# A change to a kernel

A Trainium2 kernel in Tile for eight cores. Each change is traced through the code before it is run; then its result is given, and at the end why.

## The inputs

From the reference program:

~~~python
D_MODEL = 1024
BATCH = 1
SEQ = 512
DEPTH = 1
LRU_WIDTH = 512
LRU_BLOCKS = 8
LRU_BLOCK_DIM = LRU_WIDTH // LRU_BLOCKS
LRU_CONV = 4
LRU_C = 8.0
N_HEADS = 8
HEAD_DIM = 64
ATT_WIDTH = N_HEADS * HEAD_DIM
MIX_WIDTH = LRU_WIDTH + ATT_WIDTH
IN_WIDTH = 2 * LRU_WIDTH + 3 * ATT_WIDTH
MOBA_BLOCK = 256
MOBA_TOPK = 3
Q_CHUNK = 32
D_FF = 3072
FFN_CONV = 3
PLE_DIM = 256
EPS = 1e-6
NEG = -1e30
kernel_name = "hymba_rglru_moba_convffn_ple"
_drawn_inputs = setup_float32
def setup_float32(seed: int = 0) -> dict:
    key = jax.random.key(0)
    ks = jax.random.split(key, 24)
    f32 = jnp.float32
    def nrm(k, shape, scale):
        return jax.random.normal(k, shape, f32) * scale
    def gain(k, shape):
        return 1.0 + 0.05 * jax.random.normal(k, shape, f32)
    u = jax.random.uniform(ks[9], (DEPTH, LRU_WIDTH), f32, 0.9, 0.999)
    a0 = u ** (1.0 / LRU_C)
    lru_lambda = jnp.log(a0) - jnp.log1p(-a0)
    return {
        "x": nrm(ks[0], (BATCH, SEQ, D_MODEL), 1.0),
        "p": nrm(ks[1], (DEPTH, BATCH, SEQ, PLE_DIM), 1.0),
        "ln_mix": gain(ks[2], (DEPTH, D_MODEL)),
        "w_in": nrm(ks[3], (DEPTH, D_MODEL, IN_WIDTH), D_MODEL ** -0.5),
        "conv_w": nrm(ks[4], (DEPTH, LRU_CONV, LRU_WIDTH), LRU_CONV ** -0.5),
        "conv_b": nrm(ks[5], (DEPTH, LRU_WIDTH), 0.01),
        "gate_a_w": nrm(ks[6], (DEPTH, LRU_BLOCKS, LRU_BLOCK_DIM, LRU_BLOCK_DIM), LRU_BLOCK_DIM ** -0.5),
        "gate_a_b": nrm(ks[7], (DEPTH, LRU_WIDTH), 0.01),
        "gate_x_w": nrm(ks[8], (DEPTH, LRU_BLOCKS, LRU_BLOCK_DIM, LRU_BLOCK_DIM), LRU_BLOCK_DIM ** -0.5),
        "gate_x_b": nrm(ks[10], (DEPTH, LRU_WIDTH), 0.01),
        "lru_lambda": lru_lambda,
        "q_gain": gain(ks[11], (DEPTH, HEAD_DIM)),
        "k_gain": gain(ks[12], (DEPTH, HEAD_DIM)),
        "w_out": nrm(ks[13], (DEPTH, MIX_WIDTH, D_MODEL), MIX_WIDTH ** -0.5),
        "ln_ffn": gain(ks[14], (DEPTH, D_MODEL)),
        "w_up": nrm(ks[15], (DEPTH, D_MODEL, 2 * D_FF), D_MODEL ** -0.5),
        "ffn_conv_w": nrm(ks[16], (DEPTH, FFN_CONV, D_FF), FFN_CONV ** -0.5),
        "ffn_conv_b": nrm(ks[17], (DEPTH, D_FF), 0.01),
        "w_down": nrm(ks[18], (DEPTH, D_FF, D_MODEL), D_FF ** -0.5),
        "ln_ple": gain(ks[19], (DEPTH, D_MODEL)),
        "w_ple_gate": nrm(ks[20], (DEPTH, D_MODEL, D_MODEL), D_MODEL ** -0.5),
        "w_ple_proj": nrm(ks[21], (DEPTH, PLE_DIM, D_MODEL), PLE_DIM ** -0.5),
    }
def setup_float32(seed=0):
    import zlib
    import numpy as np
    out = dict(_drawn_inputs(seed))
    spreads = {}
    factors = {'gate_a_b': 64.0,
     'gate_x_b': 60.922,
     'q_gain': 6.474,
     'k_gain': 7.162,
     'ffn_conv_b': 8.0,
     'ln_ple': 7.356,
     'conv_b': 2.798}
    for name, (base, spread) in spreads.items():
        noise = np.random.default_rng([zlib.crc32(name.encode()), seed]).standard_normal(out[name].shape)
        drawn = base * np.exp(spread * noise) if base else spread * noise
        out[name] = __import__('jax').numpy.asarray(drawn.astype(out[name].dtype))
    for name, factor in factors.items():
        out[name] = (out[name] * factor).astype(out[name].dtype)
    return out
def setup_inputs():
    return {k: jnp.asarray(v).astype(jnp.bfloat16) for k, v in setup_float32(0).items()}
~~~

## The kernel

This version passes the check below.

~~~python
import numpy as np
from concourse import mybir
import concourse.bass as bass
from concourse.libnrt import PhysicalAddress
from concourse.replica_groups import get_dma_mask_from_physical, logical_to_physical_core_id
A = mybir.ActivationFunctionType
O = mybir.AluOpType
BF = mybir.dt.bfloat16
HF = mybir.dt.float16
F32 = mybir.dt.float32
AX = mybir.AxisListType
ET = mybir.EngineType
ALL = ("core_a", "core_b", "hbm")
GROUPS = [list(range(8))]
EPS = 1e-6
NEG = -1e30
def input_shard_spec():
    return {
        "p": (None, None, ALL, None),
        "conv_w": (None, None, ALL),
        "conv_b": (None, ALL),
        "gate_a_w": (None, ALL, None, None),
        "gate_a_b": (None, ALL),
        "gate_x_w": (None, ALL, None, None),
        "gate_x_b": (None, ALL),
        "lru_lambda": (None, ALL),
        "ffn_conv_w": (None, None, ALL),
        "ffn_conv_b": (None, ALL),
        "w_down": (None, ALL, None),
    }
def kernel(tc, ins, outs):
    nc = tc.nc
    pid = nc.sync.partition_id()
    pida = nc.gpsimd.partition_id()
    with tc.sbuf_pool(name="sb", bufs=1) as sb, tc.psum_pool(name="ps", bufs=1) as pp:
        with tc.manual_schedule(engines={ET.PE, ET.Activation, ET.DVE, ET.Pool, ET.SP}):
            body(tc, ins, outs, sb, pp, pid, pida)
def body(tc, ins, outs, sb, pp, pid, pida):
    nc = tc.nc
    V, S, G, T, SP = nc.vector, nc.scalar, nc.gpsimd, nc.tensor, nc.sync
    out = outs[0]
    sync = mybir.DependencyInfo(mybir.DependencyClass.Sync, mybir.DependencyReason.SCHED_ONLY)
    def st(shape, dt, name, **kw):
        return sb.tile(shape, dt, name=name, **kw)
    def wk(name, dt=F32):
        return pp.tile([128, 512 if dt == F32 else 1024], dt, name=name, tag="wk", bufs=7)
    def after(ins_, dep):
        tc.add_manual_dep(ins_.ins, dep.ins.name, sync, reason="pace")
    x = ins["x"][0]
    xT = st([128, 8, 512], BF, "xT")
    wi = st([128, 8, 5, 64], BF, "wi")
    wsrc = ins["w_in"][0].rearrange("(k p) (g n) -> p k g n", p=128, g=5)
    for h in (0, 1):
        SP.dma_start_transpose(out=xT[:, 4 * h:4 * h + 4, :], in_=x[:, h * 512:(h + 1) * 512])
    grow = st([8, 128], BF, "grow")
    prow = st([28, 128], BF, "prow")
    pr = st([64, 140], BF, "pr")
    S.preload_act_table_set("natural_log_exp_and_others")
    ident = st([128, 128], BF, "ident")
    G.dma_start(out=grow[:], in_=ins["ln_mix"][0].rearrange("(k p) -> k p", p=128))
    G.memset(ident[:], 0.0)
    G.affine_select(out=ident[:], in_=ident[:], compare_op=O.not_equal, fill=1.0, base=0,
                    pattern=[[-1, 128]], channel_multiplier=1)
    for k in range(4):
        G.dma_start(out=wi[:, k, 0:4, :], in_=wsrc[:, k, 0:4, bass.ds(pida * 64, 64)])
    S.dma_start(out=pr[:, 134:138], in_=ins["conv_w"][0].rearrange("j c -> c j"))
    S.dma_start(out=pr[:, 0:64], in_=ins["gate_a_w"][0, 0])
    S.dma_start(out=pr[:, 64:128], in_=ins["gate_x_w"][0, 0])
    for e, c, name in ((S, 131, "lru_lambda"), (S, 130, "conv_b"), (G, 128, "gate_a_b"), (G, 129, "gate_x_b"),
                       (G, 132, "q_gain"), (G, 133, "k_gain")):
        e.dma_start(out=pr[:, c:c + 1], in_=ins[name][0].unsqueeze(1))
    for k in range(4, 8):
        SP.dma_start(out=wi[:, k, 0:4, :], in_=wsrc[:, k, 0:4, bass.ds(pid * 64, 64)])
    SP.dma_start(out=wi[:, :, 4, :], in_=wsrc[:, :, 4, bass.ds(pid * 64, 64)])
    one1 = st([128, 1], BF, "one1")
    V.memset(one1[:], 1.0 / 128)
    zt = st([128, 512], BF, "zt")
    V.memset(zt[:], 0.0)
    mhalf = st([128, 1], F32, "mhalf")
    V.memset(mhalf[:], -0.5)
    blk = st([128, 128], BF, "blk")
    V.memset(blk[:], 0.0)
    V.memset(blk[0:64, 0:64], 1.0 / 64)
    V.memset(blk[64:128, 64:128], 1.0 / 64)
    onesd = st([128, 128], BF, "onesd")
    V.memset(onesd[:], 1.0 / 1024)
    onesb = st([128, 128], BF, "onesb")
    V.memset(onesb[:], 1.0)
    epst = st([128, 1], F32, "epst")
    V.memset(epst[:], EPS)
    tiny = st([128, 1], F32, "tiny")
    V.memset(tiny[:], 1e-18)
    lnhalf = st([128, 1], F32, "lnhalf")
    V.memset(lnhalf[:], float(0.5 * np.log(0.5)))
    gwr = st([128, 128], BF, "gwr")
    gwi = st([128, 128], BF, "gwi")
    V.memset(gwr[:], 0.0)
    V.memset(gwi[:], 0.0)
    dz = st([64, 4, 192], BF, "dz")
    V.memset(dz[:], 0.0)
    xl = st([64, 515], HF, "xl")
    V.memset(xl[:, 0:3], 0.0)
    qa = st([65, 512], HF, "qa")
    ka = st([65, 512], HF, "ka")
    V.memset(qa[64:65, :], 1.0)
    identh = st([128, 128], HF, "identh")
    V.tensor_copy(identh[:], ident[:])
    onesh = st([128, 128], HF, "onesh")
    V.memset(onesh[:], 1.0)
    vv = st([128, 4, 128], HF, "vv")
    G.memset(vv[:], 1.0)
    ii2 = st([64, 128], BF, "ii2")
    V.tensor_copy(ii2[:, 0:64], ident[0:64, 0:64])
    V.tensor_copy(ii2[:, 64:128], ident[0:64, 0:64])
    sl = 2.0 ** -np.arange(1, 9, dtype=np.float64)
    tab = (sl[:, None] * (np.arange(512)[None, :] - 256)).astype(np.float16)
    tabd = nc.inline_tensor(tab, name="alibi")
    SP.dma_start(out=ka[64:65, :], in_=tabd[bass.ds(pid, 1), :])
    wo = st([128, 8, 1024], BF, "wo")
    wou = ins["w_out"][0].rearrange("(h r p) n -> h p r n", h=2, p=64)
    for r in (0, 1):
        for h in (0, 1):
            SP.dma_start(out=wo[64 * h:64 * h + 64, 4 * r:4 * r + 4, :], in_=wou[h, :, 4 * r:4 * r + 4, :])
    xo = st([64, 1024], BF, "xo")
    SP.dma_start(out=xo[:], in_=x[bass.ds(pid * 64, 64), :])
    po_ = st([64, 256], BF, "po_")
    SP.dma_start(out=po_[:], in_=ins["p"][0, 0])
    SP.dma_start(out=prow[0:8], in_=ins["ln_ffn"][0].rearrange("(k p) -> k p", p=128))
    SP.dma_start(out=prow[8:16], in_=ins["ln_ple"][0].rearrange("(k p) -> k p", p=128))
    SP.dma_start(out=prow[16:25], in_=ins["ffn_conv_w"][0].rearrange("j (k p) -> (j k) p", p=128))
    SP.dma_start(out=prow[25:28], in_=ins["ffn_conv_b"][0].rearrange("(k p) -> k p", p=128))
    wu = st([128, 8, 2, 384], BF, "wu")
    wus = ins["w_up"][0].rearrange("(k p) (g n) -> p k g n", p=128, g=2)
    SP.dma_start(out=wu[:, :, 0, :], in_=wus[:, :, 0, bass.ds(pid * 384, 384)])
    def loadu(h):
        return SP.dma_start(out=wu[:, 4 * h:4 * h + 4, 1, :], in_=wus[:, 4 * h:4 * h + 4, 1, bass.ds(pid * 384, 384)])
    loadu(0)
    loadu(1)
    jt = pp.tile([128, 512], F32, name="jt", tag="jt", bufs=1)
    def warm(n):
        for _ in range(n):
            T.matmul(jt[:], zt[:, 0:128], zt[:], start=True, stop=True)
    rsx = st([128, 4], F32, "rsx")
    sqx = st([128, 8, 512], BF, "sqx")
    sqp = st([128, 5, 512], BF, "sqp")
    xg = st([128, 8, 512], HF, "xg")
    plg, pqk, pmx, pd = wk("plg"), wk("pqk"), wk("pmx"), wk("pd")
    gmix = st([128, 8], F32, "gmix")
    lx = st([128, 512], F32, "lx")
    rb = st([128, 512], F32, "rb")
    rbh = st([128, 512], BF, "rbh")
    rbl = st([128, 512], BF, "rbl")
    ex = st([128, 512], BF, "ex")
    warm(8)
    gp = wk("gp", BF)
    T.transpose(gp[:, 0:8], grow[:], ident[0:8, 0:8])
    V.tensor_copy(gmix[:], gp[:, 0:8])
    warm(2)
    def gainx(k):
        V.tensor_scalar(xg[:, k, :], xT[:, k, :], gmix[:, k:k + 1], None, op0=O.mult)
    def squarex(k):
        if k % 4 == 3:
            V.tensor_tensor(sqx[:, k, :], xT[:, k, :], xT[:, k, :], op=O.mult)
        else:
            S.square(sqx[:, k, :], xT[:, k, :])
    def proj(k):
        for dst, g in ((pqk, 2), (plg, 0)):
            T.matmul(dst[:], wi[:, k, g:g + 2, :].rearrange("p g n -> p (g n)"), xg[:, k, :],
                     start=(k == 0), stop=(k == 7))
    def pair(o, a, b):
        V.tensor_tensor(sqp[:, o, :], a, b, op=O.add)
    squarex(3)
    for k in range(4):
        gainx(k)
    for k in range(3):
        squarex(k)
    pair(0, sqx[:, 0, :], sqx[:, 1, :])
    pair(1, sqx[:, 2, :], sqx[:, 3, :])
    warm(5)
    proj(0)
    proj(1)
    proj(2)
    proj(3)
    T.matmul(pd[:, 0:138], ii2[:], pr[:, 0:138], start=True, stop=True)
    for k in range(4, 7):
        squarex(k)
    par = st([128, 10], F32, "par")
    S.copy(par[:], pd[:, 128:138])
    for h in (0, 64):
        S.copy(gwr[h:h + 64, h:h + 64], pd[h:h + 64, 0:64])
        S.copy(gwi[h:h + 64, h:h + 64], pd[h:h + 64, 64:128])
    for j in range(4):
        G.tensor_scalar(dz[:, j, 64:128], ident[0:64, 0:64], par[0:64, 6 + j:7 + j], None, op0=O.mult)
    squarex(7)
    pair(2, sqp[:, 0, :], sqp[:, 1, :])
    for k in range(4, 8):
        gainx(k)
    pair(3, sqx[:, 4, :], sqx[:, 5, :])
    pair(4, sqx[:, 6, :], sqx[:, 7, :])
    t0 = st([128, 4], F32, "t0")
    S.activation(t0[:, 0:1], par[:, 3:4], A.Abs)
    S.activation(t0[:, 1:2], t0[:, 0:1], A.Exp, scale=-1.0)
    S.activation(t0[:, 2:3], t0[:, 1:2], A.Ln, bias=1.0)
    A1 = st([128, 1], F32, "A1")
    nA1 = st([128, 1], F32, "nA1")
    G.tensor_scalar(t0[:, 3:4], par[:, 3:4], -1.0, 0.0, op0=O.mult, op1=O.max)
    G.tensor_tensor(A1[:], t0[:, 2:3], t0[:, 3:4], op=O.add)
    G.tensor_scalar(nA1[:], A1[:], 4.0, None, op0=O.mult)
    G.tensor_scalar(A1[:], A1[:], -4.0, None, op0=O.mult)
    gb2 = st([128, 2], F32, "gb2")
    G.tensor_scalar(gb2[:], par[:, 0:2], 0.5, None, op0=O.mult)
    gq = st([128, 1], F32, "gq")
    G.tensor_scalar(gq[0:64], par[0:64, 4:5], 0.125, None, op0=O.mult)
    proj(4)
    proj(5)
    for o in (2, 3, 4):
        T.matmul(pmx[:], onesd[:], sqp[:, o, :], start=(o == 2), stop=(o == 4))
    S.activation(lx[:], pmx[:], A.Ln, bias=epst[:])
    S.activation(rb[:], lx[:], A.Exp, scale=-0.5)
    V.tensor_scalar(ex[:], pmx[:], EPS, EPS * EPS, op0=O.mult, op1=O.add)
    G.tensor_copy(rbh[:], rb[:])
    G.tensor_tensor(rbl[:], rb[:], rbh[:], op=O.subtract)
    for k in range(6, 8):
        proj(k)
    sq = st([128, 512], BF, "sq")
    S.square(sq[:], pqk[:])
    pms = wk("pms")
    T.matmul(pms[:], ident[:], ex[:], start=True, stop=False)
    T.matmul(pms[:], blk[:], sq[:], start=False, stop=True)
    V.tensor_tensor(xl[:, 3:515], plg[0:64, :], rb[0:64, :], op=O.mult)
    gs = st([128, 256], F32, "gs")
    V.tensor_tensor(gs[0:64, :], plg[64:128, 0:256], rb[64:128, 0:256], op=O.mult)
    V.tensor_tensor(gs[64:128, :], plg[64:128, 256:512], rb[64:128, 256:512], op=O.mult)
    cmask = st([128, 128], BF, "cmask")
    G.memset(cmask[:], 0.0)
    G.affine_select(out=cmask[:], in_=cmask[:], compare_op=O.is_ge, fill=NEG, base=0,
                    pattern=[[-1, 128]], channel_multiplier=1)
    y = st([128, 512], BF, "y")
    ya = st([128, 8, 64], BF, "ya")
    wd = st([128, 3, 1024], BF, "wd")
    wds = ins["w_down"][0].rearrange("(j p) n -> p j n", p=128)
    wg = st([128, 8, 1024], BF, "wg")
    wgs = ins["w_ple_gate"][0].rearrange("(k p) n -> p k n", p=128)
    wp = st([128, 2, 1024], BF, "wp")
    chunks = [(wg[:, 2 * h:2 * h + 2, :], wgs[:, 2 * h:2 * h + 2, :]) for h in range(4)]
    chunks.insert(2, (wd[:], wds))
    chunks.insert(3, (wp[:], ins["w_ple_proj"][0].rearrange("(k p) n -> p k n", p=128)))
    chunks = chunks[::-1]
    def load(n, dep=None):
        for _ in range(n):
            if chunks:
                o, i = chunks.pop()
                d = SP.dma_start(out=o, in_=i)
                if dep is not None:
                    after(d, dep)
    with tc.collective(replica_groups=GROUPS, shared_outs=[ya[:]], sems=1) as cc:
        (r1,) = cc.sems
        rq = st([128, 512], F32, "rq")
        S.activation(rq[:], pms[:], A.Ln)
        S.activation(rq[:], rq[:], A.Exp, scale=-0.5)
        S.preload_act_table_set("gelu_apprx_tanh_and_others")
        pxc = wk("pxc")
        for j in range(4):
            for h in (0, 1):
                T.matmul(pxc[:, 0:256], dz[:, j, 64 - 64 * h:192 - 64 * h], xl[:, 256 * h + j:256 * h + j + 256],
                         start=(j == 0 and h == 0), stop=(j == 3 and h == 1))
        xc = st([128, 256], BF, "xc")
        V.tensor_scalar(xc[:], pxc[:, 0:256], par[:, 2:3], None, op0=O.add)
        V.scalar_tensor_tensor(qa[0:64, :], pqk[0:64, :], gq[0:64], rq[0:64, :], op0=O.mult, op1=O.mult)
        V.scalar_tensor_tensor(ka[0:64, :], pqk[64:128, :], par[64:128, 5:6], rq[64:128, :], op0=O.mult, op1=O.mult)
        nm = st([128, 4], F32, "nm")
        dgm = st([128, 4, 128], HF, "dgm")
        sc, P = {}, {}
        def score(i):
            n = (i + 1) * 128
            sc[i] = wk("sc")
            T.matmul(sc[i][:, 0:n], qa[0:65, i * 128:(i + 1) * 128], ka[0:65, 0:n], start=True, stop=False)
            T.matmul(sc[i][:, n - 128:n], ident[:], cmask[:], start=False, stop=True)
        def rowmax(i):
            n = (i + 1) * 128
            V.tensor_reduce(nm[:, i:i + 1], sc[i][:, 0:n], axis=AX.X, op=O.max, negate=True)
            V.tensor_scalar(dgm[:, i, :], ident[:], nm[:, i:i + 1], None, op0=O.mult)
        def scoret(j):
            n = (4 - j) * 128
            sc[4 + j] = wk("sct")
            T.matmul(sc[4 + j][:, 0:n], ka[0:65, j * 128:(j + 1) * 128], qa[0:65, j * 128:512], start=True, stop=False)
            T.matmul(sc[4 + j][:, 0:128], cmask[:], ident[:], start=False, stop=False)
            T.matmul(sc[4 + j][:, 0:n], onesh[:], dgm[:, j:4, :].rearrange("p i t -> p (i t)"), start=False, stop=True)
        def expo(j):
            n = (4 - j) * 128
            P[j] = st([128, 512], HF, f"P{j}")
            S.activation(P[j][:, 0:n], sc[4 + j][:, 0:n], A.Exp)
        def pvmul(j):
            T.matmul(po[:, j * 128:512], vv[:, j, :], P[j][:, 0:512 - j * 128], start=False, stop=(j == 0))
        thr = st([128, 256], F32, "thr")
        thi = st([128, 256], F32, "thi")
        tn = st([128, 256], F32, "tn")
        gl = st([128, 256], F32, "gl")
        lt = st([128, 2, 256], F32, "lt")
        zz = st([128, 256], F32, "zz")
        mu = st([128, 256], F32, "mu")
        aa = st([128, 256], F32, "aa")
        ix = st([128, 256], F32, "ix")
        hh = st([128, 256], F32, "hh")
        hl = st([128, 1], F32, "hl")
        rv = st([64, 512], F32, "rv")
        pv, prs = wk("pv"), wk("prs")
        pz = wk("pz")
        def pvproj(i):
            c = slice(i * 128, i * 128 + 128)
            for k in range(8):
                T.matmul(pv[:, i * 64:(i + 1) * 64], xg[:, k, c], wi[:, k, 4, :], start=(k == 0), stop=(k == 7))
        pvproj(0)
        pvproj(1)
        T.matmul(pz[:, 0:256], gwr[:], xc[:], start=True, stop=True)
        T.matmul(pz[:, 256:512], gwi[:], xc[:], start=True, stop=True)
        pvproj(2)
        pvproj(3)
        for i in range(4):
            c = slice(i * 128, i * 128 + 128)
            T.matmul(prs[:, i:i + 1], rbh[:, c], one1[:], start=True, stop=False)
            T.matmul(prs[:, i:i + 1], rbl[:, c], one1[:], start=False, stop=True)
        score(3)
        score(2)
        score(1)
        score(0)
        warm(4)
        rowmax(3)
        rowmax(2)
        S.activation(thr[:], pz[:, 0:256], A.Tanh, bias=gb2[:, 0:1], scale=0.5)
        S.activation(thi[:], pz[:, 256:512], A.Tanh, bias=gb2[:, 1:2], scale=0.5)
        S.activation(tn[:], thr[:], A.Tanh, bias=nA1[:], scale=nA1[:])
        S.activation(gl[:], gs[:], A.Gelu_apprx_tanh)
        S.preload_act_table_set("natural_log_exp_and_others")
        rowmax(1)
        rowmax(0)
        V.tensor_copy(rsx[:], prs[:, 0:4])
        V.tensor_tensor(vv[:, :, 0:64], pv[:, 0:256].rearrange("p (i n) -> p i n", i=4),
                        rsx[:].unsqueeze(2).to_broadcast([128, 4, 64]), op=O.mult)
        V.scalar_tensor_tensor(ix[:], thi[:], 1.0, xc[:], op0=O.add, op1=O.mult)
        xoT = st([128, 8, 64], BF, "xoT")
        pc = st([128, 28], F32, "pc")
        pcp = wk("pcp", BF)
        T.transpose(pcp[:, 0:28], prow[:], ident[0:28, 0:28])
        V.tensor_copy(pc[:], pcp[:, 0:28])
        gffn, gple = pc[:, 0:8], pc[:, 8:16]
        tpo = wk("tpo", BF)
        for k in range(8):
            T.transpose(tpo[:, k * 64:(k + 1) * 64], xo[:, k * 128:(k + 1) * 128], ident[0:64, 0:64])
        V.tensor_copy(xoT[:].rearrange("p k t -> p (k t)"), tpo[:, 0:512])
        ptp = wk("ptp", BF)
        for k in range(2):
            T.transpose(ptp[:, k * 64:(k + 1) * 64], po_[:, k * 128:(k + 1) * 128], ident[0:64, 0:64])
        pT = st([128, 2, 64], BF, "pT")
        V.tensor_copy(pT[:].rearrange("p k t -> p (k t)"), ptp[:, 0:128])
        po = wk("po")
        for j in (3, 2, 1, 0):
            scoret(j)
            warm(2 if j > 1 else 0)
        T.matmul(po[:], zt[:, 0:128], zt[:], start=True, stop=False)
        S.activation(lt[:, 0, :], tn[:], A.Ln, bias=tiny[:])
        expo(3)
        S.activation(lt[:, 1, :], tn[:], A.Ln, bias=1.0)
        V.tensor_tensor(zz[:], lt[:, 0, :], lt[:, 1, :], op=O.subtract)
        expo(2)
        S.activation(aa[:], thr[:], A.Exp, bias=A1[:], scale=A1[:])
        expo(1)
        S.activation(mu[:], zz[:], A.Exp, scale=0.5, bias=lnhalf[:])
        expo(0)
        V.tensor_tensor(mu[:], mu[:], ix[:], op=O.mult)
        V.tensor_scalar(mu[0:64, 0:1], ix[0:64, 0:1], 0.5, None, op0=O.mult)
        for j in (3, 2, 1, 0):
            pvmul(j)
        warm(7)
        for h in (0, 256):
            S.activation(rv[:, h:h + 256], po[64:128, h:h + 256], A.Ln)
        for h in (0, 256):
            S.activation(rv[:, h:h + 256], rv[:, h:h + 256], A.Exp, scale=-1.0)
        V.tensor_tensor_scan(hh[0:64, :], aa[0:64, :], mu[0:64, :], 0.0, op0=O.mult, op1=O.add)
        V.tensor_copy(hl[64:128], hh[0:64, 255:256])
        G.tensor_tensor(y[0:64, 0:256], hh[0:64, :], gl[0:64, :], op=O.mult)
        V.tensor_tensor_scan(hh[64:128, :], aa[64:128, :], mu[64:128, :], hl[64:128], op0=O.mult, op1=O.add)
        G.tensor_tensor(y[0:64, 256:512], hh[64:128, :], gl[64:128, :], op=O.mult)
        for h in (0, 256):
            V.tensor_tensor(y[64:128, h:h + 256], po[0:64, h:h + 256], rv[:, h:h + 256], op=O.mult)
        n = cc.remote_dma_broadcast_einops(ya[:], y[:].rearrange("p (s f) -> p s f", s=8), remote_sem=r1,
                                           rearrange="R p S f -> S p R f")
        cc.wait_inc(r1, n, acquire=[ya[:]])
    ua = [st([128, 8, 128], BF, f"ua{q}") for q in range(4)]
    ra = st([128, 8, 64], F32, "ra")
    h1 = st([128, 8, 64], F32, "h1")
    def fc(tap, j):
        return pc[:, 16 + 3 * tap + j:17 + 3 * tap + j]
    sqh = st([128, 8, 64], BF, "sqh")
    def sumsq(h, hsrc, pm):
        for mm in range(4 * h, 4 * h + 4):
            T.matmul(pm[:, 0:64], onesd[:], sqh[:, mm, :], start=(mm == 0), stop=(mm == 7))
    def rstd(name, pm):
        rs = st([128, 64], F32, name)
        S.activation(rs[:], pm[:, 0:64], A.Ln, bias=epst[:])
        S.activation(rs[:], rs[:], A.Exp, scale=-0.5)
        return rs
    uav = [u[:].rearrange("p r (k t) -> p r k t", k=2) for u in ua]
    def up(dst, g, j, qs=(0, 1, 2, 3)):
        for q in qs:
            for k in (0, 1):
                T.matmul(dst[:], wu[:, 2 * q + k, g, j * 128:(j + 1) * 128], uav[q][:, :, k, :],
                         start=(q == 0 and k == 0), stop=(q == 3 and k == 1))
    with tc.collective(replica_groups=GROUPS, shared_outs=[u[:] for u in ua] + [ra[:]], sems=5) as cc:
        for q in range(4):
            m2 = slice(2 * q, 2 * q + 2)
            ph = wk("ph")
            for m in (0, 1):
                for r in range(8):
                    T.matmul(ph[:, m * 64:(m + 1) * 64], wo[:, r, (2 * q + m) * 128:(2 * q + m + 1) * 128],
                             ya[:, r, :], start=(r == 0), stop=(r == 7))
            V.tensor_tensor(h1[:, m2, :], ph[:, 0:128].rearrange("p (m t) -> p m t", m=2), xoT[:, m2, :], op=O.add)
            u = st([128, 2, 64], BF, f"u2{q}")
            V.tensor_tensor(u[:], h1[:, m2, :], gffn[:, m2].unsqueeze(2).to_broadcast([128, 2, 64]), op=O.mult)
            if q % 2:
                m4 = slice(2 * q - 2, 2 * q + 2)
                S.square(sqh[:, m4, :], h1[:, m4, :])
            n = cc.remote_dma_broadcast_einops(ua[q][:], u[:].rearrange("p k t -> p (k t)"), remote_sem=cc.sems[q],
                                               repeat="R p f -> S p R f")
        pg, pvv, ge = {}, {}, {}
        pg[0], pg[1] = wk("pg"), wk("pg")
        cc.wait_inc(cc.sems[0], n, acquire=[ua[0][:]])
        pm = wk("pm")
        sumsq(0, h1, pm)
        up(pg[0], 0, 0, (0,))
        sumsq(1, h1, pm)
        up(pg[1], 0, 1, (0,))
        rs1 = rstd("rs1", pm)
        S.preload_act_table_set("gelu_apprx_tanh_and_others")
        cc.remote_dma_broadcast_einops(ra[:], rs1[:], remote_sem=cc.sems[4], repeat="R p f -> S p R f")
        for q in range(1, 4):
            cc.wait_inc(cc.sems[q], n, acquire=[ua[q][:]])
        cc.wait_inc(cc.sems[4], n, acquire=[ra[:]])
    load(6, cc.last_trigger)
    act = [st([128, 512], BF, f"act{j}") for j in range(3)]
    parts = [(0, 1), (2, 3), (4, 5), (6,), (7,)]
    rt = [st([128, 8, 64 * len(ms)], HF, f"rt{q}") for q, ms in enumerate(parts)]
    dp = [st([128, 8, len(ms), 64], HF, f"dp{q}") for q, ms in enumerate(parts)]
    with tc.collective(replica_groups=GROUPS, shared_outs=[a[:] for a in rt], sems=5) as cc:
        raf = ra[:].rearrange("p r t -> p (r t)")
        def conv(j):
            gr = st([128, 512], F32, f"gr{j}", **({"tag": f"x{j}"} if j < 2 else {}))
            V.tensor_tensor(gr[:], pg[j][:], raf, op=O.mult)
            gc = st([128, 512], F32, f"gc{j}", **({"tag": f"x{2 + j}"} if j < 2 else {}))
            V.tensor_scalar(gc[:], gr[:], fc(2, j), fc(3, j), op0=O.mult, op1=O.add)
            V.scalar_tensor_tensor(gc[:, 1:512], gr[:, 0:511], fc(1, j), gc[:, 1:512], op0=O.mult, op1=O.add)
            V.scalar_tensor_tensor(gc[:, 2:512], gr[:, 0:510], fc(0, j), gc[:, 2:512], op0=O.mult, op1=O.add)
            ge[j] = st([128, 512], BF if j == 2 else F32, f"ge{j}")
            if j == 2:
                S.activation(ge[j][:], gc[:], A.Gelu_apprx_tanh)
            else:
                S.activation(gc[:], gc[:], A.Gelu_apprx_tanh)
                G.tensor_tensor(ge[j][:], gc[:], raf, op=O.mult)
        def gainw(ks):
            for k in ks:
                if k in (4, 5):
                    G.tensor_scalar(wg[:, k, :], wg[:, k, :], gple[:, k:k + 1], None, op0=O.mult)
                else:
                    S.activation(wg[:, k, :], wg[:, k, :], A.Copy, scale=gple[:, k:k + 1])
        def glu(j):
            if j == 2:
                vr = st([128, 512], BF, "vr")
                V.tensor_tensor(vr[:], pvv[j][:], raf, op=O.mult)
                V.tensor_tensor(act[j][:], vr[:], ge[j][:], op=O.mult)
            else:
                V.tensor_tensor(act[j][:], pvv[j][:], ge[j][:], op=O.mult)
        pdn = {}
        def down(m, js):
            if m not in pdn:
                pdn[m] = wk("pdn")
            for j in js:
                T.matmul(pdn[m][:], wd[:, j, m * 128:(m + 1) * 128], act[j][:], start=(j == 0), stop=(j == 2))
        def flush(m):
            q = min(m // 2, 3) + (m == 7)
            o = dp[q][:, :, m - parts[q][0], :]
            i = pdn[m][:].rearrange("p (s t) -> p s t", s=8)
            if m in (1, 3):
                V.tensor_copy(o, i)
            else:
                S.copy(o, i)
            if m == parts[q][-1]:
                n = cc.remote_dma_broadcast_einops(rt[q][:], dp[q][:].rearrange("p s m t -> p s (m t)"),
                                                   remote_sem=cc.sems[q], rearrange="R p S f -> S p R f")
                cc.wait_inc(cc.sems[q], n, acquire=[rt[q][:]])
        up(pg[0], 0, 0, (1,))
        up(pg[1], 0, 1, (1,))
        up(pg[0], 0, 0, (2, 3))
        up(pg[1], 0, 1, (2, 3))
        gainw((0, 1))
        conv(0)
        pg[2], pvv[0], pvv[1], pvv[2] = wk("pg"), wk("pvv"), wk("pvv"), wk("pvv")
        up(pg[2], 0, 2)
        gainw((2,))
        conv(1)
        gainw((4, 5))
        gainw((3,))
        up(pvv[0], 1, 0)
        conv(2)
        up(pvv[1], 1, 1)
        glu(0)
        up(pvv[2], 1, 2)
        ppt = pp.tile([128, 512], F32, name="ppt", tag="jt", bufs=1)
        for h in (0, 1):
            for k in range(2):
                T.matmul(ppt[64 * h:64 * h + 64, :], pT[:, k, :], wp[:, k, 512 * h:512 * h + 512],
                         start=(k == 0), stop=(k == 1))
        pph = st([128, 512], HF, "pph")
        S.mul(pph[:], ppt[:], 0.5)
        glu(1)
        gainw((6, 7))
        glu(2)
        for j in (0, 1):
            for m in range(4):
                down(m, (j,))
        for m in range(4):
            down(m, (2,))
            flush(m)
        for m in range(4, 8):
            down(m, (0, 1, 2))
            flush(m)
    om = [st([128, 256], BF, f"om{c}") for c in (0, 1)]
    oa = [st([128, 7, 256], BF, "oa0"), st([128, 7, 256], BF, "oa1")]
    for c in (0, 1):
        G.memset(oa[c][:], 0.0)
    h2 = st([128, 8, 64], HF, "h2")
    base = st([128, 512], HF, "base")
    sq2 = st([128, 8, 2, 64], BF, "sq2")
    th = st([128, 512], HF, "th")
    msc = st([128, 1], F32, "msc")
    rsc = st([128, 1], F32, "rsc")
    with tc.collective(replica_groups=GROUPS, shared_outs=[o[:] for o in oa], sems=2) as cc:
        ph2 = {}
        def collect_v(q):
            ms = slice(parts[q][0], parts[q][-1] + 1)
            t1 = st([128, 4, 128], HF, f"t1{q}")
            t2 = st([128, 2, 128], HF, f"t2{q}")
            t3 = st([128, 128], HF, f"t3{q}")
            V.tensor_tensor(t1[:], rt[q][:, 0:4, :], rt[q][:, 4:8, :], op=O.add)
            V.tensor_tensor(t2[:], t1[:, 0:2, :], t1[:, 2:4, :], op=O.add)
            V.tensor_tensor(t3[:], t2[:, 0, :], t2[:, 1, :], op=O.add)
            V.tensor_tensor(h2[:, ms, :], t3[:].rearrange("p (m t) -> p m t", t=64), h1[:, ms, :], op=O.add)
            S.square(sq2[:, ms, :, :], h2[:, ms, :].unsqueeze(2).to_broadcast([128, len(parts[q]), 2, 64]))
        def collect(q):
            w = 64 * len(parts[q])
            ph2[q] = wk("ph2") if q < 4 else pp.tile([128, 512], F32, name="ph24", tag="jt", bufs=1)
            for r in range(8):
                T.matmul(ph2[q][:, 0:w], ident[:], rt[q][:, r, :], start=(r == 0), stop=(r == 7))
            ms = slice(parts[q][0], parts[q][-1] + 1)
            V.tensor_tensor(h2[:, ms, :], ph2[q][:, 0:w].rearrange("p (m t) -> p m t", t=64), h1[:, ms, :], op=O.add)
            S.square(sq2[:, ms, :, :], h2[:, ms, :].unsqueeze(2).to_broadcast([128, len(parts[q]), 2, 64]))
        def gate(q):
            for k in parts[q]:
                for h in (0, 1):
                    T.matmul(pgt[64 * h:64 * h + 64, :], h2[:, k, :], wg[:, k, 512 * h:512 * h + 512],
                             start=(k == 0), stop=(k == 7))
                T.transpose(hT[64 * (k // 4):64 * (k // 4) + 64, 128 * (k % 4):128 * (k % 4) + 128], h2[:, k, :], identh[:])
        def stat(q):
            for k in parts[q]:
                T.matmul(pmc[:, 0:1], sq2[:, k, :, :].rearrange("p a t -> p (a t)"), onesd[:, 0:1],
                         start=(k == 0), stop=(k == 7))
        pgt, hT, pmc = wk("pgt"), wk("hT", HF), wk("pmc")
        collect_v(0)
        collect_v(1)
        gate(0)
        collect(2)
        gate(1)
        V.tensor_tensor(base[0:64, :], hT[0:64, 0:512], pph[0:64, :], op=O.add)
        collect(3)
        collect(4)
        stat(0)
        stat(1)
        stat(2)
        gate(2)
        stat(3)
        stat(4)
        V.tensor_scalar(msc[:], pmc[:, 0:1], 4.0, 4.0 * EPS, op0=O.mult, op1=O.add)
        G.tensor_tensor(rsc[:], msc[:], mhalf[:], op=O.pow)
        gate(3)
        gate(4)
        V.tensor_tensor(base[64:128, :], hT[64:128, 0:512], pph[64:128, :], op=O.add)
        for c in (0, 1):
            f = slice(256 * c, 256 * c + 256)
            S.activation(th[:, f], pgt[:, f], A.Tanh, scale=rsc[:])
        for c in (0, 1):
            f = slice(256 * c, 256 * c + 256)
            V.tensor_tensor(th[:, f], th[:, f], pph[:, f], op=O.mult)
            V.tensor_tensor(om[c][:], th[:, f], base[:, f], op=O.add)
        dst = out[0].rearrange("(r t) (h c f) -> c h t r f", t=64, h=2, c=2)
        for c in (0, 1):
            for h in (0, 1):
                S.dma_start(out=dst[c, h, :, 0], in_=om[c][64 * h:64 * h + 64])
        for arm in tc.SwitchCoreId([ET.Pool], n=128):
            rank = arm.logical % 8
            phys = [logical_to_physical_core_id(arm.logical - rank + r) for r in range(8)]
            root = PhysicalAddress.from_phys(phys[0])
            if not rank:
                cc.wait_entry_barrier(synchronizes=[o[:] for o in oa])
            for c in (0, 1):
                if rank:
                    cc.remote_dma(oa[c][:, rank - 1, :], om[c][:], remote_sem=cc.sems[c], pid=root.pnc, routing_id=root.rid,
                                  dma_engine_mask=get_dma_mask_from_physical(phys[rank], phys[0]))
            for c in (0, 1):
                if not rank:
                    n = sum(get_dma_mask_from_physical(q, phys[0]).bit_count() for q in phys[1:])
                    cc.wait_inc(cc.sems[c], n, acquire=[oa[c][:]])
        for c in (0, 1):
            for h in (0, 1):
                SP.dma_start(out=dst[c, h, :, 1:8], in_=oa[c][64 * h:64 * h + 64])
~~~

## The check

Each version is built for the chip and then run in the instruction-level simulator with its race detector on. The run must end, and the outputs must be finite and agree with the reference within bounds. A version can fail by a data race, a semaphore race, a deadlock, NaN or inf, wrong values, a read of memory that it has not written, or a refusal by the build. The simulator fills memory that was never written with NaN and refuses most reads of bytes that still belong to an earlier tile. Tile gives a tile its slot at its first write; tiles of one tag take their slots in the order in which the code first writes them, while other ready work may be reordered; a deadlock over slots is found when the kernel is built.

## Change 1, to the kernel above

~~~diff
--- before.py
+++ after.py
@@ -181,22 +181,38 @@
     proj(1)
     proj(2)
     proj(3)
-    T.matmul(pd[:, 0:138], ii2[:], pr[:, 0:138], start=True, stop=True)
     for k in range(4, 7):
         squarex(k)
-    par = st([128, 10], F32, "par")
-    S.copy(par[:], pd[:, 128:138])
-    for h in (0, 64):
-        S.copy(gwr[h:h + 64, h:h + 64], pd[h:h + 64, 0:64])
-        S.copy(gwi[h:h + 64, h:h + 64], pd[h:h + 64, 64:128])
     for j in range(4):
-        G.tensor_scalar(dz[:, j, 64:128], ident[0:64, 0:64], par[0:64, 6 + j:7 + j], None, op0=O.mult)
+        G.tensor_scalar(dz[:, j, 64:128], ident[0:64, 0:64], pr[:, 134 + j:135 + j], None, op0=O.mult)
     squarex(7)
     pair(2, sqp[:, 0, :], sqp[:, 1, :])
     for k in range(4, 8):
         gainx(k)
     pair(3, sqx[:, 4, :], sqx[:, 5, :])
     pair(4, sqx[:, 6, :], sqx[:, 7, :])
+    proj(4)
+    proj(5)
+    for o in (2, 3, 4):
+        T.matmul(pmx[:], onesd[:], sqp[:, o, :], start=(o == 2), stop=(o == 4))
+    S.activation(lx[:], pmx[:], A.Ln, bias=epst[:])
+    S.activation(rb[:], lx[:], A.Exp, scale=-0.5)
+    V.tensor_scalar(ex[:], pmx[:], EPS, EPS * EPS, op0=O.mult, op1=O.add)
+    G.tensor_copy(rbh[:], rb[:])
+    G.tensor_tensor(rbl[:], rb[:], rbh[:], op=O.subtract)
+    for k in range(6, 8):
+        proj(k)
+    T.matmul(pd[:, 0:138], ii2[:], pr[:, 0:138], start=True, stop=True)
+    par = st([128, 10], F32, "par")
+    S.copy(par[:], pd[:, 128:138])
+    for h in (0, 64):
+        S.copy(gwr[h:h + 64, h:h + 64], pd[h:h + 64, 0:64])
+        S.copy(gwi[h:h + 64, h:h + 64], pd[h:h + 64, 64:128])
+    sq = st([128, 512], BF, "sq")
+    S.square(sq[:], pqk[:])
+    pms = wk("pms")
+    T.matmul(pms[:], ident[:], ex[:], start=True, stop=False)
+    T.matmul(pms[:], blk[:], sq[:], start=False, stop=True)
     t0 = st([128, 4], F32, "t0")
     S.activation(t0[:, 0:1], par[:, 3:4], A.Abs)
     S.activation(t0[:, 1:2], t0[:, 0:1], A.Exp, scale=-1.0)
@@ -211,22 +227,6 @@
     G.tensor_scalar(gb2[:], par[:, 0:2], 0.5, None, op0=O.mult)
     gq = st([128, 1], F32, "gq")
     G.tensor_scalar(gq[0:64], par[0:64, 4:5], 0.125, None, op0=O.mult)
-    proj(4)
-    proj(5)
-    for o in (2, 3, 4):
-        T.matmul(pmx[:], onesd[:], sqp[:, o, :], start=(o == 2), stop=(o == 4))
-    S.activation(lx[:], pmx[:], A.Ln, bias=epst[:])
-    S.activation(rb[:], lx[:], A.Exp, scale=-0.5)
-    V.tensor_scalar(ex[:], pmx[:], EPS, EPS * EPS, op0=O.mult, op1=O.add)
-    G.tensor_copy(rbh[:], rb[:])
-    G.tensor_tensor(rbl[:], rb[:], rbh[:], op=O.subtract)
-    for k in range(6, 8):
-        proj(k)
-    sq = st([128, 512], BF, "sq")
-    S.square(sq[:], pqk[:])
-    pms = wk("pms")
-    T.matmul(pms[:], ident[:], ex[:], start=True, stop=False)
-    T.matmul(pms[:], blk[:], sq[:], start=False, stop=True)
     V.tensor_tensor(xl[:, 3:515], plg[0:64, :], rb[0:64, :], op=O.mult)
     gs = st([128, 256], F32, "gs")
     V.tensor_tensor(gs[0:64, :], plg[64:128, 0:256], rb[64:128, 0:256], op=O.mult)
@@ -253,6 +253,7 @@
                 d = SP.dma_start(out=o, in_=i)
                 if dep is not None:
                     after(d, dep)
+    load(1)
     with tc.collective(replica_groups=GROUPS, shared_outs=[ya[:]], sems=1) as cc:
         (r1,) = cc.sems
         rq = st([128, 512], F32, "rq")
@@ -334,10 +335,30 @@
         S.preload_act_table_set("natural_log_exp_and_others")
         rowmax(1)
         rowmax(0)
+        V.tensor_tensor(zz[:], lt[:, 0, :], lt[:, 1, :], op=O.subtract)
         V.tensor_copy(rsx[:], prs[:, 0:4])
         V.tensor_tensor(vv[:, :, 0:64], pv[:, 0:256].rearrange("p (i n) -> p i n", i=4),
                         rsx[:].unsqueeze(2).to_broadcast([128, 4, 64]), op=O.mult)
         V.scalar_tensor_tensor(ix[:], thi[:], 1.0, xc[:], op0=O.add, op1=O.mult)
+        po = wk("po")
+        for j in (3, 2, 1, 0):
+            scoret(j)
+            warm(2 if j > 1 else 0)
+        T.matmul(po[:], zt[:, 0:128], zt[:], start=True, stop=False)
+        S.activation(lt[:, 0, :], tn[:], A.Ln, bias=tiny[:])
+        S.activation(lt[:, 1, :], tn[:], A.Ln, bias=1.0)
+        expo(3)
+        expo(2)
+        S.activation(aa[:], thr[:], A.Exp, bias=A1[:], scale=A1[:])
+        expo(1)
+        S.activation(mu[:], zz[:], A.Exp, scale=0.5, bias=lnhalf[:])
+        expo(0)
+        V.tensor_tensor(mu[:], mu[:], ix[:], op=O.mult)
+        V.tensor_scalar(mu[0:64, 0:1], ix[0:64, 0:1], 0.5, None, op0=O.mult)
+        for j in (3, 2, 1, 0):
+            pvmul(j)
+        warm(5)
+        warm(2)
         xoT = st([128, 8, 64], BF, "xoT")
         pc = st([128, 28], F32, "pc")
         pcp = wk("pcp", BF)
@@ -348,30 +369,12 @@
         for k in range(8):
             T.transpose(tpo[:, k * 64:(k + 1) * 64], xo[:, k * 128:(k + 1) * 128], ident[0:64, 0:64])
         V.tensor_copy(xoT[:].rearrange("p k t -> p (k t)"), tpo[:, 0:512])
+        warm(1)
         ptp = wk("ptp", BF)
         for k in range(2):
             T.transpose(ptp[:, k * 64:(k + 1) * 64], po_[:, k * 128:(k + 1) * 128], ident[0:64, 0:64])
         pT = st([128, 2, 64], BF, "pT")
         V.tensor_copy(pT[:].rearrange("p k t -> p (k t)"), ptp[:, 0:128])
-        po = wk("po")
-        for j in (3, 2, 1, 0):
-            scoret(j)
-            warm(2 if j > 1 else 0)
-        T.matmul(po[:], zt[:, 0:128], zt[:], start=True, stop=False)
-        S.activation(lt[:, 0, :], tn[:], A.Ln, bias=tiny[:])
-        expo(3)
-        S.activation(lt[:, 1, :], tn[:], A.Ln, bias=1.0)
-        V.tensor_tensor(zz[:], lt[:, 0, :], lt[:, 1, :], op=O.subtract)
-        expo(2)
-        S.activation(aa[:], thr[:], A.Exp, bias=A1[:], scale=A1[:])
-        expo(1)
-        S.activation(mu[:], zz[:], A.Exp, scale=0.5, bias=lnhalf[:])
-        expo(0)
-        V.tensor_tensor(mu[:], mu[:], ix[:], op=O.mult)
-        V.tensor_scalar(mu[0:64, 0:1], ix[0:64, 0:1], 0.5, None, op0=O.mult)
-        for j in (3, 2, 1, 0):
-            pvmul(j)
-        warm(7)
         for h in (0, 256):
             S.activation(rv[:, h:h + 256], po[64:128, h:h + 256], A.Ln)
         for h in (0, 256):
~~~

### Trace

1. Hunks in order.
 - Hunk 1: the `pd` matmul, `par`, `gwr`/`gwi` copies move after `proj(7)`; the `dz` build now takes its scalar from `pr[:, 134 + j:135 + j]` (BF, SBUF) instead of `par` (F32); the `pmx`, `lx`, `rb`, `ex`, `rbh`, `rbl`, `sq`, `pms` block moves before `t0`.
 - Hunk 2: removes the old copy of that block.
 - Hunk 3: `load(1)` before the first collective.
 - Hunk 4: `zz` subtract moves ahead of both `lt` activations; `po`, `scoret`, `expo`, `pvmul` move before `pcp`, `tpo`, `ptp`; tag `wk` order changes.
 - Hunk 5: `warm(1)` added, old block removed.

2. Is the `dz` scalar legal? `pr` is `[64, 140]` BF; columns 134 to 137 are written by `S.dma_start(out=pr[:, 134:138], ...)`. For j=0 the column is 134, for j=3 it is 137. `par[:, 6+j]` was `pd[:, 134+j]` through `ii2`, so the values match exactly. The operand is `[64,1]` on partitions 0 to 63, as are `ident[0:64]` and `dz`. The Trainium skill says the Vector engine reads a `[P,1]` scalar at its own dtype; for GpSimd it does not say. That stays a residual doubt.

3. Does the moved `pd` block feed its readers? `par` is now written after `proj(7)`; its first readers are `t0`, `gb2`, `gq`, all printed after it, then `xc` and `ka`. `gwr` and `gwi` are read by the `pz` matmuls, later still. `ex` is written before the `pms` matmul that reads it, and `sq` before the second. `pd` holds a `wk` slot from its first write.

4. Slots of `wk`, seven of them. First-write order was pqk, plg (proj(0)), with `gp` first; then pd, pmx, pms. Now gp, pqk, plg, pmx, pd, pms: six. Next pxc is seventh. Then pv takes gp's slot, pz the next free one, prs, sc×4, and so on. Releases of pd after the `gwi` copies and pmx after `ex` both occur earlier in program order than pv. No wait on a later instruction there.

5. `load(1)`: `chunks` reversed, pop gives `wg` 0:2, an SP DMA into `wg[:, 0:2, :]`. Readers come much later (`gainw((0, 1))`). Then `load(6, ...)` pops the remaining five and stops on `if chunks`. The count of six holds: four plus two inserts.

6. Now hunk 4: the printed order is
 `V.tensor_tensor(zz[:], lt[:, 0, :], lt[:, 1, :], op=O.subtract)` and afterwards `S.activation(lt[:, 0, :], tn[:], A.Ln, bias=tiny[:])`, `S.activation(lt[:, 1, :], tn[:], A.Ln, bias=1.0)`. Who writes `lt` before the subtract? `lt = st([128, 2, 256], F32, "lt")` is only a declaration with its own name. Searching the earlier lines: `tn` is written by the second Tanh, but no line writes `lt`. Under the old order both Ln lines preceded the subtract. Dependencies are traced as instructions are issued, so the subtract cannot acquire a read-after-write edge on lines coming after it; the Ln lines instead become write-after-read behind it.

7. What does that read see? `lt` is a tile whose first access is a read. Tile gives a slot at first write, so the read meets a tile with no written bytes. The simulator reports it as a read of unwritten memory. If NaN did flow on, `mu` = exp(0.5·zz+lnhalf) would be NaN on everything except column 0 of the lower half, and the scan would carry it. The unwritten read comes first.

8. Remaining order in hunk 4. `po = wk("po")` is before `pvmul` and `T.matmul(po[:], zt..., start=True, stop=False)` precedes them. Allocation by first write: sc×4, sct×4, po, then pcp, tpo, ptp. The sct tiles need slots of pv, prs, pz, sc; `vv` and `rsx` copies precede them, `thi` reads pz before, rowmax reads sc before. `po` is held until the `y` multiply on V, while pcp, tpo, ptp take slots freed by `expo`. These are satisfiable. `pc` and `xoT` are read only in the second collective, and `pT` in the third, so moving them later is harmless.

9. `warm(5); warm(2)` and `warm(1)` write only `jt`, nobody reads it until `ppt` takes the tag; no effect.

10. Weighing: the `lt` read before any writer is certain on every schedule, and is met at the subtract. The bf16 GpSimd scalar is only an open doubt. NaN output would be a consequence of the same fault, behind it. Forecast: the version fails as a read of memory never written.

Verdict before the run: it reads memory that it has not written, or goes out of bounds (chance of passing: 2 in 100).

### Result

The version read memory that it had not written, or went out of bounds.

~~~text
concourse.bass_interp.WorkerFailure: Worker process crashed during simulation: 1 (exit code 1), 2 (exit code 1), 3 (exit code 1), 4 (exit code 1), 5 (exit code 1), 6 (exit code 1), 7 (exit code 1), 8 (exit code 1)
Worker 1 raised RuntimeError: Attempt to read data for sbuf tensor lt_345 (id: 67) accessed memory that's uninitialized
(The other workers' errors are in this exception's `raised`, and on stderr.)
~~~

## Trying a fix

Steps 6 and 7 found this fault: the uninitialized sbuf tensor `lt_345` (id 67), named by worker 1, is `lt`, read by the moved `zz` subtract. A repair must put that subtract after both `A.Ln` activations and before the `mu` exponential.

~~~diff
--- before.py
+++ after.py
@@ -336,5 +336,4 @@
         rowmax(1)
         rowmax(0)
-        V.tensor_tensor(zz[:], lt[:, 0, :], lt[:, 1, :], op=O.subtract)
         V.tensor_copy(rsx[:], prs[:, 0:4])
         V.tensor_tensor(vv[:, :, 0:64], pv[:, 0:256].rearrange("p (i n) -> p i n", i=4),
@@ -348,4 +347,5 @@
         S.activation(lt[:, 0, :], tn[:], A.Ln, bias=tiny[:])
         S.activation(lt[:, 1, :], tn[:], A.Ln, bias=1.0)
+        V.tensor_tensor(zz[:], lt[:, 0, :], lt[:, 1, :], op=O.subtract)
         expo(3)
         expo(2)
~~~

Both halves of `lt` are now written before the subtract, and `zz` before `mu`. On Vector, `vv` and `ix` precede the wait for the two logarithms, which need nothing from it, so no cycle arises. Four `sct` tiles and `po` hold five of seven `wk` slots; `pcp` and `tpo` can take the others, and `ptp` one freed by an `expo`. A later fault hidden by the early stop is the remaining risk, and a small one. Chance of passing: 93 in 100.

The patched version passed the check.

The run confirms that `lt` is written before it is read and that no second fault shows in the simulator; the patched version was not run on a chip. The patch cures the fault and adds no more order than the data needs. It gives up one line of the change, the subtract's place right after `rowmax(0)`; the rest stays. No other reader was found above its writer, and no hunk was tested alone.

## Why change 1 failed

Dependencies are tracked from the accesses made so far, in the order in which the code issues them. A read therefore gets a read-after-write edge only to writes issued before it. Before the change both Ln lines stood above the subtract and supplied those edges.

A chip would be harmed too (not run): the subtract would use whatever SBUF held, so `zz`, then `mu` and the scan into `hh`, would be wrong.

The trace in hindsight. The forecast was right. Steps 6 and 7 decided it.

Step 4's first-write order and its count of seven hold. Step 6 is false in calling the writer of `tn` the second Tanh: it is the third Tanh line, after those of `thr` and `thi`. Step 8 is false in saying that `pc` is read only in the second collective: `gple` in `gainw` and `fc` in `conv` read it in the third as well. Those reads also stand after the moved copy, so the move is still harmless. Step 8's claim that `pcp`, `tpo` and `ptp` take slots freed by `expo` is not shown either: the four `sct` tiles and `po` take five of the seven slots, so `pcp` and `tpo` can take the others. None of these touches the forecast.

Step 2 left the BF16 Pool scalar open. The patched version leaves that line alone and passed, which settles it for the build and simulator only. Step 8's "These are satisfiable" was asserted without a slot-by-slot run; the patched version keeps that tile order, so its pass closes the doubt about the build.

To carry over. When a reader is moved up past other lines, search for the writers of each operand and confirm that the writes whose values the reader needs stand above the new position; a tile's declaration is not a write.
